# Causal mask for the differential-attention scores: seeding the PSUM score banks from ScalarE instead of adding the mask by matmul

A Trainium2 kernel in raw Bass, reviewed for correctness before it was run.

## The reference

~~~python
import math
import jax, jax.numpy as jnp
from jax import lax
import numpy as np
D_MODEL = 2048
BATCH = 1
SEQ = 256
DEPTH = 2
MEM_LEN = 256
MEM_HEADS = 4
MEM_HEAD_DIM = 128
MEM_WIDTH = MEM_HEADS * MEM_HEAD_DIM
MIX_WIDTH = D_MODEL - MEM_WIDTH
POOL_WINDOWS = (2, 4, 8, 16)
N_POOL_GROUPS = len(POOL_WINDOWS)
POOL_GROUP_DIM = MIX_WIDTH // N_POOL_GROUPS
DIFF_HEADS = 12
DIFF_QK_DIM = 64
DIFF_V_DIM = 2 * DIFF_QK_DIM
ROPE_DIM = DIFF_QK_DIM // 4
ROPE_THETA = 500000.0
Q_BLOCK = 128
D_FF = 5632
CONV_WIDTH = 3
LN_EPS = 1e-5
RMS_EPS = 1e-6
DEEPNORM_ALPHA = (2.0 * DEPTH) ** 0.25
DEEPNORM_BETA = (8.0 * DEPTH) ** -0.25
N_POOL_LAYERS = (DEPTH + 1) // 2
N_DIFF_LAYERS = DEPTH // 2
POOL_IN_WIDTH = MIX_WIDTH + MEM_WIDTH
DIFF_IN_WIDTH = 3 * MIX_WIDTH + MEM_WIDTH
kernel_name = 'hybrid_pool_diffattn_deepnorm'
def _layernorm(x, g, b):
    xf = x.astype(jnp.float32)
    mu = jnp.mean(xf, axis=-1, keepdims=True)
    var = jnp.mean(jnp.square(xf - mu), axis=-1, keepdims=True)
    y = (xf - mu) * lax.rsqrt(var + LN_EPS)
    return (y * g.astype(jnp.float32) + b.astype(jnp.float32)).astype(x.dtype)
def _rmsnorm(x, g):
    xf = x.astype(jnp.float32)
    y = xf * lax.rsqrt(jnp.mean(jnp.square(xf), axis=-1, keepdims=True) + RMS_EPS)
    return (y * g.astype(jnp.float32)).astype(x.dtype)
def _rotary(x, cos, sin):
    half = ROPE_DIM // 2
    x1 = x[..., :half]
    x2 = x[..., half:ROPE_DIM]
    return jnp.concatenate([x1 * cos - x2 * sin, x2 * cos + x1 * sin, x[..., ROPE_DIM:]], axis=-1)
def _pool_mixer(h, w_groups, scale):
    B, S, _ = h.shape
    hf = h.astype(jnp.float32).reshape(B, S, N_POOL_GROUPS, POOL_GROUP_DIM)
    csum = jnp.cumsum(hf, axis=1)
    t = jnp.arange(1, S + 1, dtype=jnp.float32)
    outs = []
    for g, w in enumerate(POOL_WINDOWS):
        cg = csum[:, :, g]
        lag = jnp.pad(cg, ((0, 0), (w, 0), (0, 0)))[:, :S]
        cnt = jnp.minimum(t, float(w))[None, :, None]
        outs.append((cg - lag) / cnt - hf[:, :, g])
    d = jnp.stack(outs, axis=2).astype(h.dtype)
    y = jnp.einsum('bsgc,gcd->bsgd', d, w_groups).reshape(B, S, MIX_WIDTH)
    return y * scale
def _diff_attention(q, k, v, lam):
    B, S = q.shape[:2]
    n_blk = S // Q_BLOCK
    scale = DIFF_QK_DIM ** -0.5
    qb = jnp.moveaxis(q.reshape(B, n_blk, Q_BLOCK, DIFF_HEADS, 2, DIFF_QK_DIM), 1, 0)
    starts = jnp.arange(n_blk, dtype=jnp.int32) * Q_BLOCK
    key_pos = jnp.arange(S, dtype=jnp.int32)
    def one_block(args):
        q_blk, start = args
        s = jnp.einsum('bqhcd,bkhcd->bhcqk', q_blk, k).astype(jnp.float32) * scale
        q_pos = start + jnp.arange(Q_BLOCK, dtype=jnp.int32)
        causal = key_pos[None, :] <= q_pos[:, None]
        s = jnp.where(causal, s, -jnp.inf)
        p = jax.nn.softmax(s, axis=-1)
        a = p[:, :, 0] - lam * p[:, :, 1]
        return jnp.einsum('bhqk,bkhd->bqhd', a.astype(v.dtype), v)
    o = lax.map(one_block, (qb, starts))
    return jnp.moveaxis(o, 0, 1).reshape(B, S, DIFF_HEADS, DIFF_V_DIM)
def _mem_attention(q_mem, mem, w_kv):
    B, S, _ = q_mem.shape
    q = q_mem.reshape(B, S, MEM_HEADS, MEM_HEAD_DIM)
    kv = mem @ w_kv
    k = kv[..., :MEM_WIDTH].reshape(B, MEM_LEN, MEM_HEADS, MEM_HEAD_DIM)
    v = kv[..., MEM_WIDTH:].reshape(B, MEM_LEN, MEM_HEADS, MEM_HEAD_DIM)
    s = jnp.einsum('bshd,bmhd->bhsm', q, k).astype(jnp.float32) * (MEM_HEAD_DIM ** -0.5)
    p = jax.nn.softmax(s, axis=-1)
    o = jnp.einsum('bhsm,bmhd->bshd', p.astype(v.dtype), v)
    return o.reshape(B, S, MEM_WIDTH)
def _conv_ffn(x, w_up, conv_w, conv_b, w_down):
    S = x.shape[1]
    h = x @ w_up
    hp = jnp.pad(h, ((0, 0), (CONV_WIDTH - 1, 0), (0, 0)))
    hc = conv_b + sum(conv_w[kk] * hp[:, kk:kk + S] for kk in range(CONV_WIDTH))
    gate = hc[..., :D_FF]
    up = hc[..., D_FF:]
    return (jax.nn.silu(gate) * up) @ w_down
def setup_inputs(seed: int = 0) -> dict:
    key = jax.random.key(seed)
    ks = jax.random.split(key, 24)
    def nrm(k, shape, scale):
        return jax.random.normal(k, shape, jnp.float32) * scale
    x = nrm(ks[0], (BATCH, SEQ, D_MODEL), 1.0)
    mem = nrm(ks[1], (BATCH, MEM_LEN, D_MODEL), 1.0)
    positions = jnp.broadcast_to(jnp.arange(SEQ, dtype=jnp.int32)[None, :], (BATCH, SEQ))
    pool_w_in = nrm(ks[2], (N_POOL_LAYERS, D_MODEL, POOL_IN_WIDTH), D_MODEL ** -0.5)
    pool_w = nrm(ks[3], (N_POOL_LAYERS, N_POOL_GROUPS, POOL_GROUP_DIM, POOL_GROUP_DIM), POOL_GROUP_DIM ** -0.5)
    pool_scale = 1.0 + nrm(ks[4], (N_POOL_LAYERS, MIX_WIDTH), 0.1)
    diff_w_in = nrm(ks[5], (N_DIFF_LAYERS, D_MODEL, DIFF_IN_WIDTH), D_MODEL ** -0.5)
    diff_lambda_q1 = nrm(ks[6], (N_DIFF_LAYERS, DIFF_QK_DIM), 0.1)
    diff_lambda_k1 = nrm(ks[7], (N_DIFF_LAYERS, DIFF_QK_DIM), 0.1)
    diff_lambda_q2 = nrm(ks[8], (N_DIFF_LAYERS, DIFF_QK_DIM), 0.1)
    diff_lambda_k2 = nrm(ks[9], (N_DIFF_LAYERS, DIFF_QK_DIM), 0.1)
    diff_subln_g = 1.0 + nrm(ks[10], (N_DIFF_LAYERS, DIFF_V_DIM), 0.02)
    mem_w_kv = nrm(ks[11], (DEPTH, D_MODEL, 2 * MEM_WIDTH), D_MODEL ** -0.5)
    w_out = nrm(ks[12], (DEPTH, D_MODEL, D_MODEL), DEEPNORM_BETA * D_MODEL ** -0.5)
    ln1_g = 1.0 + nrm(ks[13], (DEPTH, D_MODEL), 0.02)
    ln1_b = nrm(ks[14], (DEPTH, D_MODEL), 0.02)
    ffn_w_up = nrm(ks[15], (DEPTH, D_MODEL, 2 * D_FF), D_MODEL ** -0.5)
    ffn_conv_w = nrm(ks[16], (DEPTH, CONV_WIDTH, 2 * D_FF), CONV_WIDTH ** -0.5)
    ffn_conv_b = nrm(ks[17], (DEPTH, 2 * D_FF), 0.02)
    ffn_w_down = nrm(ks[18], (DEPTH, D_FF, D_MODEL), DEEPNORM_BETA * D_FF ** -0.5)
    ln2_g = 1.0 + nrm(ks[19], (DEPTH, D_MODEL), 0.02)
    ln2_b = nrm(ks[20], (DEPTH, D_MODEL), 0.02)
    return {'x': x, 'mem': mem, 'positions': positions,
            'pool_w_in': pool_w_in, 'pool_w': pool_w, 'pool_scale': pool_scale,
            'diff_w_in': diff_w_in, 'diff_lambda_q1': diff_lambda_q1, 'diff_lambda_k1': diff_lambda_k1,
            'diff_lambda_q2': diff_lambda_q2, 'diff_lambda_k2': diff_lambda_k2, 'diff_subln_g': diff_subln_g,
            'mem_w_kv': mem_w_kv, 'w_out': w_out, 'ln1_g': ln1_g, 'ln1_b': ln1_b,
            'ffn_w_up': ffn_w_up, 'ffn_conv_w': ffn_conv_w, 'ffn_conv_b': ffn_conv_b,
            'ffn_w_down': ffn_w_down, 'ln2_g': ln2_g, 'ln2_b': ln2_b}
def reference(x, mem, positions, pool_w_in, pool_w, pool_scale, diff_w_in, diff_lambda_q1,
              diff_lambda_k1, diff_lambda_q2, diff_lambda_k2, diff_subln_g, mem_w_kv, w_out,
              ln1_g, ln1_b, ffn_w_up, ffn_conv_w, ffn_conv_b, ffn_w_down, ln2_g, ln2_b):
    B, S, _ = x.shape
    inv_freq = ROPE_THETA ** (-jnp.arange(0, ROPE_DIM, 2, dtype=jnp.float32) / ROPE_DIM)
    ang = positions.astype(jnp.float32)[..., None] * inv_freq
    cos = jnp.cos(ang)[:, :, None, None, :].astype(x.dtype)
    sin = jnp.sin(ang)[:, :, None, None, :].astype(x.dtype)
    for i in range(DEPTH):
        j = i // 2
        if i % 2 == 0:
            h = x @ pool_w_in[j]
            mix = _pool_mixer(h[..., :MIX_WIDTH], pool_w[j], pool_scale[j])
            q_mem = h[..., MIX_WIDTH:]
        else:
            h = x @ diff_w_in[j]
            q = h[..., :MIX_WIDTH].reshape(B, S, DIFF_HEADS, 2, DIFF_QK_DIM)
            k = h[..., MIX_WIDTH:2 * MIX_WIDTH].reshape(B, S, DIFF_HEADS, 2, DIFF_QK_DIM)
            v = h[..., 2 * MIX_WIDTH:3 * MIX_WIDTH].reshape(B, S, DIFF_HEADS, DIFF_V_DIM)
            q_mem = h[..., 3 * MIX_WIDTH:]
            q = _rotary(q, cos, sin)
            k = _rotary(k, cos, sin)
            lam_init = 0.8 - 0.6 * math.exp(-0.3 * i)
            lam = (jnp.exp(jnp.sum(diff_lambda_q1[j].astype(jnp.float32) * diff_lambda_k1[j].astype(jnp.float32)))
                   - jnp.exp(jnp.sum(diff_lambda_q2[j].astype(jnp.float32) * diff_lambda_k2[j].astype(jnp.float32)))
                   + lam_init)
            o = _diff_attention(q, k, v, lam)
            mix = (_rmsnorm(o, diff_subln_g[j]) * (1.0 - lam_init)).reshape(B, S, MIX_WIDTH)
        mem_o = _mem_attention(q_mem, mem, mem_w_kv[i])
        y = jnp.concatenate([mix, mem_o], axis=-1) @ w_out[i]
        x = _layernorm(DEEPNORM_ALPHA * x + y, ln1_g[i], ln1_b[i])
        f = _conv_ffn(x, ffn_w_up[i], ffn_conv_w[i], ffn_conv_b[i], ffn_w_down[i])
        x = _layernorm(DEEPNORM_ALPHA * x + f, ln2_g[i], ln2_b[i])
    return x
_drawn_inputs = setup_inputs
def setup_inputs(seed=0):
    import zlib
    import numpy as np
    out = dict(_drawn_inputs(seed))
    spreads = {}
    factors = {'diff_lambda_q1': 200.0,
     'diff_lambda_k1': 3.535,
     'diff_lambda_k2': 77.971,
     'diff_subln_g': 23.081,
     'ffn_conv_b': 6.529}
    for name, (base, spread) in spreads.items():
        noise = np.random.default_rng([zlib.crc32(name.encode()), seed]).standard_normal(out[name].shape)
        drawn = base * np.exp(spread * noise) if base else spread * noise
        out[name] = __import__('jax').numpy.asarray(drawn.astype(out[name].dtype))
    for name, factor in factors.items():
        out[name] = (out[name] * factor).astype(out[name].dtype)
    return out
~~~

## The kernel before

This version passed the check below.

Parts that the change does not touch are left out, as marked.

~~~python
import math
from contextlib import ExitStack
import numpy as np
import concourse.bass as bass
from concourse import mybir
F32 = mybir.dt.float32
F32R = mybir.dt.float32r
I32 = mybir.dt.int32
ALU = mybir.AluOpType
ACT = mybir.ActivationFunctionType
AX = mybir.AxisListType
P = 128
DEPTH = 2
S = 256
TT = S // P
D = 2048
KT = D // P
MEM_HEADS = 4
MEM_W = 512
MIX = D - MEM_W
MIX_T = MIX // P
WINDOWS = (2, 4, 8, 16)
GROUP_T = MIX_T // len(WINDOWS)
DOUBLINGS = [w.bit_length() - 1 for w in WINDOWS]
POOL_STEPS = max(DOUBLINGS) + 2
HEADS = 12
QK = 64
ROPE_HALF = 8
ROPE_THETA = 500000.0
D_FF = 5632
FF_T = D_FF // P
CHUNK = 512
PIECE = 4
SLOTS = 4
HALVES = 2
APART, POOL_APART = 8, 24
SPLIT_MARGIN, MOVING_MARGIN, STATIONARY_MARGIN = 16, 48, 16
FF_CHUNKS = D_FF // CHUNK
DIFF_W = 3 * MIX + MEM_W
HALF = CHUNK // 2
LAST_BANK = (6, 7, 3)
HEAD_BANK = 2
GAP_BLANKS = 14
OUT_PARTS = ((0, slice(0, 1024)), (0, slice(1024, D))) + tuple((1, slice(q * CHUNK, (q + 1) * CHUNK)) for q in range(4))
ALPHA = (2.0 * DEPTH) ** 0.25
LN_EPS = 1e-5
RMS_EPS = 1e-6
LAM_INIT = 0.8 - 0.6 * math.exp(-0.3 * 1)
RSQRT_MAGIC, RSQRT_STEP, RSQRT_CENTRE = 1595932665.0, 0.703952253, 2.38924456
MASKED = -1e30
PAD = max(WINDOWS)
CONV_COLS = 2 * FF_T
LN_COL = 4 * CONV_COLS
SCALE_COL = LN_COL + 4 * KT
TABLE = SCALE_COL + MIX_T
POOL_ORDER = (3, 2, 1, 0)
DIFF_ORDER = (9, 0, 3, 1, 4, 6, 2, 5, 7, 8)
DIFF_LAST = DIFF_W // CHUNK - 1
POOL_W_PIECES = (2, 1, 0)
OUT_PIECES = ((3, 2, 1, 0), (3, 0, 1, 2))
POOL_KT = [PIECE * p + j for p in POOL_W_PIECES for j in range(PIECE)]
POOL_ENDS = [[f(POOL_KT.index(kt) for kt in range(GROUP_T * g, GROUP_T * g + GROUP_T)) for f in (min, max)] for g in range(4)]
POOL_BANK = (3, 2, 7, 6, 5, 4)
QK_PAIRS = [(w, half) for w in DIFF_ORDER if w == 9 or w < 6 for half in range(2)]
QK_SLOT = [4 * DIFF_ORDER.index(w) + 5 + half for w, half in QK_PAIRS]
ROTATED = {w: n + 1 for n, w in enumerate(w for w in DIFF_ORDER if w < 6)}
SCORE_SLOT = [4 * DIFF_ORDER.index(3 + h // 4) + 7 + h % 4 for h in range(HEADS)]
VALUE_AT = [(25, 2), (26, 2), (28, 2), (29, 2), (36, 2), (36, 3), (37, 2), (37, 3), (40, 1), (40, 1), (40, 2), (40, 2)]
SQUARE_AT = [(27, 2), (28, 2), (30, 2), (31, 2), (37, 2), (37, 3), (38, 2), (38, 3), (41, 1), (41, 2), (41, 2), (41, 3)]
MEM_SLOT = (5, 8)
MEM_PARTS = ((0, 1), (1, 2), (2, 4), (4, 6), (6, 8), (8, 12), (12, 16))
SINGLES = 2 * PIECE
NORM_AT = ((32, 2), (40, 2), (42, 0))
MIX_BANKED_AT = ((38, 0), (38, 1), (40, 3), (41, 0), (42, 1), (42, 2))
MIX_SCALE_AT = ((39, 1), (39, 2), (41, 1), (41, 2), (43, 0), (43, 1))
MIX_HI_AT = ((39, 2), (39, 3), (41, 2), (42, 0), (43, 0), (43, 1))
MIX_LO_AT = ((39, 3), (40, 0), (41, 3), (42, 1), (43, 1), (43, 2))
MIX_BANK = (0, 1, 4, 5, 2, 3)
# ... lines 79 to 117 left out
def build(nc, a):
    ctx = ExitStack()
    def sb(name, shape, dt=F32, stack=ctx):
        return stack.enter_context(nc.sbuf_tensor(name, shape, dt))
    def sem(name):
        return ctx.enter_context(nc.semaphore(name))
# ... lines 124 to 140 left out
    _, _, kvbuf, qmT0, _, memT, mem_raw, x_raw = region("memory", [
        split_x, margin, ("kv", [P, 8, 512], F32), ("qmT", [P, MEM_HEADS, S], F32), ("moving_margin", [P, MOVING_MARGIN], F32), ("memT", [P, KT, 2, S], F32R),
        ("mem", [P, KT, S], F32), ("x", [P, KT, S], F32)])
    _, _, _, _, _, dT, pool_h, pool_a, pool_b, probs0, _, pool_hi2, pool_lo2 = region("pool", [
        split_x, margin, ("kv", [P, 8, 512], F32), ("qmT", [P, MEM_HEADS, S], F32), ("moving_margin", [P, MOVING_MARGIN], F32), ("dT", [P, MIX_T, 2, S], F32R),
        ("h", [P, 4, PAD + S], F32), ("a", [P, 4, PAD + S], F32), ("b", [P, 4, PAD + S], F32),
        ("probs", [P, 2, TT, S], F32), ("apart", [P, POOL_APART], F32)] + [(f"w_{x}", [P, 2, CHUNK], F32R) for x in ("hi", "lo")])
    _, _, h_tok, qkT, qmT1, kv1, probs1, scores, square, rot = region("diff", [
        split_x, margin, ("h_tok", [P, TT, DIFF_W], F32), ("qkT", [P, HEADS, 2 * S], F32), ("qmT", [P, MEM_HEADS, S], F32),
        ("kv", [P, 4, 512], F32), ("probs", [P, 2, TT, S], F32),
        ("scores", [P, TT, 2, S], F32), ("square", [P, 2 * TT, P], F32), ("rot", [P, 4, 128], F32)])
    held_split = [(f"w_{x}", [P, PIECE, CHUNK], F32R) for x in ("hi", "lo")]
    apart = ("apart", [P, APART], F32)
    pair_split = [(f"w_{x}", [P, 2, CHUNK], F32R) for x in ("hi", "lo")]
    _, _, _, _, up_hi2, up_lo2, _, up_hi, up_lo = region("up_head", [
        split_x, margin, ("act", [P, FF_T - 2 * PIECE - 5, 2, S], F32R), apart] + [("pair_" + n, shape, dt) for n, shape, dt in pair_split] + [
        ("rest", [P, 2 * S - APART], F32)] + held_split)
    _, _, _, kv_hi2, kv_lo2 = region("kv_head", [split_x, margin, apart] + pair_split)
    _, _, diff_hi, diff_lo = region("diff_head", [split_x, margin] + held_split)
    out_gb, _, last_hi, last_lo = region("last", [("gb", [P, 2, D], F32), margin] + held_split)
    sb("regions", [P, (KT + FF_T) * 2 * S + STATIONARY_MARGIN])
    table = sb("table", [P, DEPTH, TABLE])
    ident = sb("ident", [P, P])
    mask = sb("mask", [P, P])
    ident_r = sb("ident_r", [P, P], F32R)
    mask_r = sb("mask_r", [P, P], F32R)
    stats = sb("stats", [P, TT, 8, 6])
    mean_var = sb("mean_var", [P, TT, 2])
    rs1 = sb("rs1", [P, TT, 4])
    rs_v = sb("rs_v", [P, TT, HEADS])
    rs_y = sb("rs_y", [P, TT, HEADS])
    rs_t = sb("rs_t", [P, TT, HEADS])
    rs_u = sb("rs_u", [P, TT, HEADS])
    mx = sb("mx", [P, 16])
    sums = sb("sums", [P, 16])
    recip = sb("recip", [P, HEADS, TT, 2])
    fold = sb("fold", [P, TT])
    lam_in = sb("lam_in", [P, 4, QK])
    lam = sb("lam", [P, 4])
    subln = sb("subln", [P, 1])
    steps16 = sb("steps16", [P, PAD], I32)
    pool_fix = sb("pool_fix", [P, len(WINDOWS), PAD])
    pos_i = sb("pos_i", [P, TT], I32)
    trig = sb("trig", [P, 7, TT, ROPE_HALF])
    acc = ctx.enter_context(nc.psum_tensor("acc", [P, 8, 512], F32))
    kv1_dram = nc.dram_tensor("kv1_dram", [P, 4, 512], F32, kind="Internal").ap()
    qmT = (qmT0, qmT1)
# ... lines 188 to 232 left out
    table_loaded, small_loaded = sem("table_loaded"), sem("small_loaded")
    zeroed, ident_made, steps_made, pads_made = sem("zeroed"), sem("ident_made"), sem("steps_made"), sem("pads_made")
    rounded, blank_made = sem("rounded"), sem("blank_made")
    pool_evacuated, pool_diffed, dT_hi, dT_made = sem("pool_evacuated"), sem("pool_diffed"), sem("dT_hi"), sem("dT_made")
    qm_evacuated = sem("qm_evacuated")
# ... lines 238 to 245 left out
    split = {s: sem(f"{s}_split") for s in stages}
    head_banked, head_hi, head_made = sem("head_banked"), sem("head_hi"), sem("head_made")
    mem_scored = [sem(f"mem_scored{l}") for l in range(2)]
    mem_shifted = [sem(f"mem_shifted{l}") for l in range(2)]
    mem_exped = [sem(f"mem_exped{l}") for l in range(2)]
    mem_probs = [sem(f"mem_probs{l}") for l in range(2)]
    mem_pT = [sem(f"mem_pT{l}") for l in range(2)]
    mem_pT_copied = [sem(f"mem_pT_copied{l}") for l in range(2)]
    mem_o_made = [sem(f"mem_o_made{l}") for l in range(2)]
    mem_o_copied = [sem(f"mem_o_copied{l}") for l in range(2)]
    z_made = [[sem(f"z_made{l}{n}") for n in range(2)] for l in range(2)]
    tokens0_summed, tokens1_half = sem("tokens0_summed"), sem("tokens1_half")
    gb_loaded, gb_free = sem("gb_loaded"), sem("gb_free")
    tap_now = [[sem(f"tap_now{l}{s}") for s in range(2)] for l in range(2)]
    conv_made = [[sem(f"conv_made{l}{s}") for s in range(2)] for l in range(2)]
    silu_made = [sem(f"silu_made{l}") for l in range(2)]
    product_made = [sem(f"product_made{l}") for l in range(2)]
    act_hi = [sem(f"act_hi{l}") for l in range(2)]
    act_made = [sem(f"act_made{l}") for l in range(2)]
    h_evacuated = sem("h_evacuated")
    trig_arg, trig_made = sem("trig_arg"), sem("trig_made")
    lam_sum, lam_exp = sem("lam_sum"), sem("lam_exp")
    rotated, qk_banked, qk_copied = sem("rotated"), sem("qk_banked"), sem("qk_copied")
    scored, shifted, exped, mixed = sem("scored"), sem("shifted"), sem("exped"), sem("mixed")
    att_T, att_copied, o_made, squared = sem("att_T"), sem("att_copied"), sem("o_made"), sem("squared")
    o_normed = sem("o_normed")
    out_made, out_stored = sem("out_made"), sem("out_stored")
    block = ctx.enter_context(nc.Block())
    @block.sync
    def _(sp):
        def load_piece(st, c, k, w, col, piece=None):
            free = st.slot_split(c, k)
            if not (isinstance(free, int) and free <= 0):
                sp.wait_ge(lo_made, free)
            r = (k if piece is None else piece) * PIECE * P
            src = w[r:r + PIECE * P, bass.ds(col, st.width)].rearrange("(j p) n -> p j n", p=P)
            dst = raw[:, k % SLOTS, :].rearrange("p (j n) -> p j n", n=CHUNK)[:, :, 0:st.width]
            sp.dma_start(dst, src).then_inc(piece_loaded[k % SLOTS], 16)
        def load_chunk(st, c, w, col, pieces=None):
            for k in range(st.pieces):
                load_piece(st, c, k, w, col, pieces[k] if pieces else None)
        def load_rows(l, n, n_ln, c):
            sp.wait_ge(gb_free, 4 * n_ln + 1 + c)
            for i, name in enumerate((f"ln{n + 1}_g", f"ln{n + 1}_b")):
                sp.dma_start(gb[:, i, :], a[name][l:l + 1, bass.ds(c * CHUNK, CHUNK)].broadcast_to([P, CHUNK])).then_inc(gb_loaded, 16)
        def load_mem(i):
            lo, hi = MEM_PARTS[i]
# ... lines 293 to 308 left out
        for i, name in enumerate(("diff_lambda_q1", "diff_lambda_q2", "diff_lambda_k1", "diff_lambda_k2")):
            sp.dma_start(lam_in[:, i, :], a[name][0:1, :].broadcast_to([P, QK])).then_inc(small_loaded, 16)
        sp.dma_start(subln[:, :], a["diff_subln_g"].rearrange("a p -> p a")).then_inc(small_loaded, 16)
        for t in range(TT):
# ... lines 313 to 322 left out
        for l in range(DEPTH):
# ... lines 324 to 335 left out
            def load_pair(g):
                load_chunk(s_up[l], 2 * g, a["ffn_w_up"][l], g * CHUNK)
                load_chunk(s_up[l], 2 * g + 1, a["ffn_w_up"][l], g * CHUNK + D_FF)
            with nc.sync.Fori(0, 4) as g:
                load_pair(g)
                load_rows(l, 0, 2 * l, g)
            with nc.sync.Fori(4, FF_CHUNKS) as g:
                load_pair(g)
            load_chunk(s_down[l], 0, a["ffn_w_down"][l], 0)
            if l == 1:
                sp.wait_ge(granule_used, s_up[1].used(2 * FF_CHUNKS - 1))
                for i, name in enumerate(("ln2_g", "ln2_b")):
                    sp.dma_start(out_gb[:, i, :], a[name][1:2, :].broadcast_to([P, D])).then_inc(out_gb_loaded, 16)
            with nc.sync.Fori(1, 4) as c:
                load_chunk(s_down[l], c, a["ffn_w_down"][l], c * CHUNK)
        out_rows = a["out"][0].rearrange("(t p) n -> p t n", p=P)
        for n, (t, cols) in enumerate(OUT_PARTS):
            sp.wait_ge(out_made, n + 1)
            sp.dma_start(out_rows[:, t, cols], x_tok[:, t, cols]).then_inc(out_stored, 16)
        sp.wait_ge(out_stored, 16 * len(OUT_PARTS))
    @block.gpsimd
    def _(pool):
        nc.gpsimd.memset(ident[:, :], 0.0).then_inc(zeroed, 1)
        nc.gpsimd.memset(mask[:, :], 0.0).then_inc(zeroed, 1)
        pool.wait_ge(zeroed, 2)
        nc.gpsimd.affine_select(out=ident[:, :], in_=ident[:, :], compare_op=ALU.not_equal, fill=1.0,
                                base=0, pattern=[[-1, P]], channel_multiplier=1).then_inc(ident_made, 1)
        nc.gpsimd.affine_select(out=mask[:, :], in_=mask[:, :], compare_op=ALU.is_ge, fill=MASKED,
                                base=0, pattern=[[-1, P]], channel_multiplier=1).then_inc(ident_made, 1)
        nc.gpsimd.iota(steps16[:, :], pattern=[[1, PAD]], base=1, channel_multiplier=0).then_inc(steps_made, 1)
        nc.gpsimd.memset(gb[:, :, :], 0.0).then_inc(gb_free, 1)
        pool.wait_ge(granule_used, s_kv.used(3))
        nc.gpsimd.memset(pool_h[:, :, 0:PAD], 0.0).then_inc(pads_made, 1)
    @block.scalar
    def _(act_e):
        def hi_granule(st, c, k, j):
            if j == 0:
                act_e.wait_ge(piece_loaded[k % SLOTS], st.loaded(c, k))
            hi, _ = split_place(st, c, k, j)
            free = st.split_free(c, k, j)
            if st in split_head and isinstance(c, int) and (c, k) == (0, 0) or st in s_up and apart_at(st, c, k, j):
                free = s_down0.granule(3, 2, 0) if st is s_diff else s_out[0 if st is s_up0 else 1].used(0)
            if st is s_down1 and isinstance(c, int) and (c, k) == (3, st.pieces - 1):
                free = s_up1.used(2 * FF_CHUNKS - 1)
            if not (isinstance(free, int) and free <= 0):
                act_e.wait_ge(granule_used, free)
            nc.scalar.activation(hi, raw[:, k % SLOTS, j * CHUNK:j * CHUNK + st.width],
                                 ACT.Copy).then_inc(hi_made, 1)
        def hi_piece(st, c, k):
            for j in range(PIECE):
                hi_granule(st, c, k, j)
        def split_hi(stage, b, dst, kt0, src, before=0):
# ... lines 388 to 390 left out
            else:
                act_e.wait_ge(banked[stage], b + 1)
            nc.scalar.activation(dst[:, kt0:kt0 + 2, 0, :], two(src), ACT.Copy).then_inc(hi_split[stage], 1)
        def first_chunk(st, l, n):
            stage, x = f"ln{n + 1}_{l}", normed_x[n]
# ... lines 396 to 428 left out
        def mem_pT_out(l, h):
            act_e.wait_ge(mem_pT[l], h + 1)
            nc.scalar.activation(probs[l][:, h % 2, :, :], two(acc[:, 6, :]), ACT.Copy).then_inc(mem_pT_copied[l], 1)
        def mem_o_out(l, h):
            act_e.wait_ge(mem_o_made[l], h + 1)
            nc.scalar.activation(qmT[l][:, h, :], acc[:, 7, 0:S], ACT.Copy).then_inc(mem_o_copied[l], 1)
        def mem_o_hi(l, b):
            act_e.wait_ge(mem_o_copied[l], 2 * b + 2)
            nc.scalar.activation(x_rows[:, MIX_T + 2 * b:MIX_T + 2 * b + 2, 0, :], qmT[l][:, 2 * b:2 * b + 2, :],
                                 ACT.Copy).then_inc(hi_split[f"mem_o{l}"], 1)
        def mem_beside(l, n, j, first):
            for h in range(MEM_HEADS):
# ... lines 441 to 464 left out
        def act_hi_part(l, b, g):
            act_e.wait_ge(product_made[l], g * 2 + (b + 1))
            nc.scalar.activation(act[:, bass.ds(g * 4 + 2 * b, 2), 0, :], two(conv[:, 1, b, :]), ACT.Copy).then_inc(act_hi[l], 1)
        def kv_out(c):
            act_e.wait_ge(granule_used, s_kv.used(c))
            b = 2 * (c % 2)
            nc.scalar.activation(kvbuf[:, 2 * c:2 * c + 2, :], acc[:, b:b + 2, :], ACT.Copy).then_inc(kv_evacuated, 1)
        def mem_hi(lo, hi):
            for part, loaded in zip(MEM_PARTS, mem_loaded):
                if part[0] == lo:
                    act_e.wait_ge(loaded, 16)
            nc.scalar.activation(memT[:, lo:hi, 0, :], mem_raw[:, lo:hi, :], ACT.Copy).then_inc(hi_split["mem"], 1)
        def x_hi(b):
            if b % 2 == 0:
                act_e.wait_ge(x_loaded[b // 2], 16)
            nc.scalar.activation(xT[:, 2 * b:2 * b + 2, 0, :], x_raw[:, 2 * b:2 * b + 2, :], ACT.Copy).then_inc(hi_split["x"], 1)
        for n in range(16):
            c, k = n // 4, n % 4
            for j in range(PIECE):
                i = PIECE * n + j
                if i < 2:
                    mem_hi(i, i + 1)
                elif i < KT and i % 2 == 0:
                    mem_hi(i, i + 2)
                if i < SINGLES:
                    act_e.wait_ge(granule_loaded[i], 16)
                    nc.scalar.activation(w_hi[:, s_kv.split_at(k, j), :], raw[:, k, j * CHUNK:(j + 1) * CHUNK], ACT.Copy).then_inc(hi_made, 1)
                else:
                    hi_granule(s_kv, c, k, j)
                if 8 <= n and j == 1:
                    x_hi(n - 8)
                if c > 0 and k == 0 and j == 3:
                    kv_out(c - 1)
                if (n, j) == (13, 0):
                    act_e.wait_ge(ident_made, 2)
                    nc.scalar.activation(ident_r[:, :], ident[:, :], ACT.Copy).then_inc(rounded, 1)
                    nc.scalar.activation(mask_r[:, :], mask[:, :], ACT.Copy).then_inc(rounded, 1)
                if (n, j) == (15, 1):
                    act_e.wait_ge(trig_arg, 1)
                    nc.scalar.activation(trig[:, 0:2, :, :].rearrange("p a t n -> p (a t n)"),
                                         trig[:, 2:4, :, :].rearrange("p a t n -> p (a t n)"), ACT.Sin).then_inc(trig_made, 1)
        def pool_out(c):
            act_e.wait_ge(granule_used, s_pool_in.used(c))
            if c > 1:
                act_e.wait_ge(dT_made, c - 1)
            b = 2 * (c % 2)
            nc.scalar.activation(pool_h[:, :, PAD:PAD + S], acc[:, b:b + 2, :].rearrange("p b (k s) -> p (b k) s", k=2),
                                 ACT.Copy).then_inc(pool_evacuated, 1)
        def dT_hi_part(c):
            act_e.wait_ge(pool_diffed, c)
            kt = 4 * POOL_ORDER[c]
            nc.scalar.activation(dT[:, kt:kt + 4, 0, :], pool_h[:, :, PAD:PAD + S], ACT.Copy).then_inc(dT_hi, 1)
        for n in range(16):
            c, k = n // 4, n % 4
            for j in range(PIECE):
                hi_granule(s_pool_in, c, k, j)
                mem_beside(0, n, j, MEM_SLOT[0])
                if (k, j) == (0, 3):
                    if c == 0:
                        kv_out(3)
                    elif c == 1:
                        act_e.wait_ge(granule_used, s_pool_in.used(0))
                        nc.scalar.activation(qmT0[:, :, :], acc[:, 0:2, :].rearrange("p b (k s) -> p (b k) s", k=2),
                                             ACT.Copy).then_inc(qm_evacuated, 1)
                    else:
                        pool_out(c - 1)
# ... lines 531 to 545 left out
        for l in range(DEPTH):
# ... lines 547 to 553 left out
            else:
                def h_out(c):
                    act_e.wait_ge(granule_used, s_diff.used(c))
                    b, col = 2 * (c % 2), DIFF_ORDER[c] * CHUNK
                    nc.scalar.activation(h_tok[:, :, col:col + CHUNK], acc[:, b:b + 2, :], ACT.Copy).then_inc(h_evacuated, 1)
                def qk_out(i):
                    act_e.wait_ge(qk_banked, i + 1)
                    w, half = QK_PAIRS[i]
                    if w == 9:
                        nc.scalar.activation(qmT1[:, 2 * half:2 * half + 2, :], two(acc[:, 6, :]), ACT.Copy).then_inc(qk_copied, 1)
                    else:
                        h, is_key = 4 * (w % 3) + 2 * half, w // 3
                        nc.scalar.activation(qkT[:, h:h + 2, is_key * S:(is_key + 1) * S], two(acc[:, 6, :]), ACT.Copy,
                                             scale=1.0 if is_key else float(QK) ** -0.5).then_inc(qk_copied, 1)
                def head_exp(h):
                    act_e.wait_ge(shifted, h + 1)
                    if h > 0:
                        act_e.wait_ge(att_T, h)
                    for t in range(TT):
                        for m in range(2):
                            i = 2 * t + m
                            keys = slice(t * P, t * P + (t + 1) * P)
                            ins = nc.scalar.activation(scores[:, t, m, 0:(t + 1) * P], acc[:, 4 + m, keys], ACT.Exp,
                                                       bias=mx[:, i:i + 1], accum_out=sums[:, i:i + 1])
                    ins.then_inc(exped, 1)
                def att_out(h):
                    act_e.wait_ge(att_T, h + 1)
                    nc.scalar.activation(qkT[:, h, P:4 * P], acc[:, 6, P:4 * P], ACT.Copy).then_inc(att_copied, 1)
                def o_out(h):
                    bank_of = acc[:, value_bank(h), :].rearrange("p (h t n) -> p h t n", h=2, t=TT)
                    if h % 2 == 0:
                        act_e.wait_ge(o_made, h + 2)
                        act_e.wait_ge(squared, 2 * h)
                        nc.scalar.activation(h_tok[:, :, h * P:(h + 2) * P].rearrange("p t (h n) -> p h t n", h=2), bank_of, ACT.Copy)
                    for t in range(TT):
                        nc.scalar.activation(square[:, 2 * (h % 2) + t, :], bank_of[:, h % 2, t, :], ACT.Square, scale=recip[:, h, t, 0:1],
                                             accum_out=rs_v[:, t, h:h + 1]).then_inc(squared, 1)
                def beside(n, j):
                    mem_beside(1, n, j, MEM_SLOT[1])
                    if (n % 4, j) == (0, 3) and n > 0:
                        h_out(n // 4 - 1)
                    for i in range(len(QK_PAIRS)):
                        if (n, j) == (QK_SLOT[i] + 1, 3):
                            qk_out(i)
                    for h in range(HEADS):
                        if (n, j) == (SCORE_SLOT[h] + 1, 0):
                            head_exp(h)
                        if (n, j) == (SCORE_SLOT[h] + 2, 1):
                            att_out(h)
# ... lines 603 to 664 left out
    def _(dve):
# ... lines 666 to 793 left out
        def resid_affine(l, n, n_ln, c, i):
            x = x_tok[:, :, bass.ds(c * CHUNK, CHUNK)]
            row = gb[:, i:i + 1, :].broadcast_to([P, TT, CHUNK])
            if i == 0:
                dve.wait_ge(banked[f"ln{n + 1}_{l}"], KT // 2)
# ... lines 799 to 918 left out
        def pool_step(f, n, g, i):
# ... lines 920 to 927 left out
            if i == doublings:
                first = src[:, fs, PAD:2 * PAD]
                order.then(nc.vector.tensor_tensor(first, first, pool_fix[:, g:g + 1, :].broadcast_to([P, n, PAD]), ALU.mult))
            if i == doublings + 1:
                ins = nc.vector.scalar_tensor_tensor(pool_h[:, fs, PAD:PAD + S], src[:, fs, PAD:PAD + S], 1.0 / WINDOWS[g],
# ... lines 933 to 988 left out
        for l in range(DEPTH):
# ... lines 990 to 1005 left out
            else:
                def rotate(c):
# ... lines 1008 to 1015 left out
                    shape = [P, TT, CHUNK // QK, ROPE_HALF]
                    cos = trig[:, 0, :, :].rearrange("p t (a n) -> p t a n", a=1).broadcast_to(shape)
                    sin = trig[:, 1, :, :].rearrange("p t (a n) -> p t a n", a=1).broadcast_to(shape)
                    tmp = [rot[:, i, :].rearrange("p (t h n) -> p t h n", t=TT, n=ROPE_HALF) for i in range(4)]
                    order.then(nc.vector.tensor_tensor(tmp[0], x1, cos, ALU.mult))
# ... lines 1021 to 1025 left out
                def head_max(h):
                    dve.wait_ge(scored, h + 1)
                    if h > 0:
                        dve.wait_ge(exped, h)
                    for t in range(TT):
                        ins = nc.vector.tensor_reduce(mx[:, 2 * t:2 * t + 2], acc[:, 4:6, t * P:t * P + (t + 1) * P], AX.X, ALU.max, negate=True)
                    ins.then_inc(shifted, 1)
                def head_mix(h):
                    dve.wait_ge(exped, h + 1)
                    order.done(nc.vector.reciprocal(recip[:, h, :, :], sums[:, 0:4].rearrange("p (t m) -> p t m", m=2)))
                    for t in range(TT):
# ... lines 1037 to 1039 left out
                    for t in range(TT):
                        keys = slice(0, (t + 1) * P)
                        ins = nc.vector.scalar_tensor_tensor(scores[:, t, 0, keys], scores[:, t, 1, keys], fold[:, t:t + 1],
                                                             scores[:, t, 0, keys], ALU.mult, ALU.add)
                    ins.then_inc(mixed, 1)
                def norm_heads(h0):
                    dve.wait_ge(squared, 2 * (h0 + 4))
# ... lines 1047 to 1051 left out
                    for t in range(TT):
                        o = h_tok[:, t, h0 * P:(h0 + 4) * P].rearrange("p (h n) -> p h n", n=P)
                        r = rs_y[:, t, h0:h0 + 4].rearrange("p (h a) -> p h a", a=1).broadcast_to([P, 4, P])
                        ins = nc.vector.tensor_tensor(o, o, r, ALU.mult)
                        ins.then_inc(o_normed, 1)
                def beside(n, j):
# ... lines 1058 to 1061 left out
                    if (n % 4, j) == (1, 0) and c > 0 and DIFF_ORDER[c] < 6:
                        rotate(c)
                    for h in range(HEADS):
                        if (n, j) == (SCORE_SLOT[h], 3):
                            head_max(h)
# ... lines 1067 to 1123 left out
            ffn_up(0)
            loop(1, 5, 9, lambda g: ffn_pair(g, True))
            loop(5, FF_CHUNKS, 8, lambda g: ffn_pair(g, False))
            last = FF_CHUNKS - 1
            lo_piece(s_down[l], 0, 0)
# ... lines 1129 to 1169 left out
    def _(pe):
        def product3(out, w, x, start, stop):
            pe.matmul(out, w[0], x[0], start=start, stop=False, skip_group_check=True)
            pe.matmul(out, w[0], x[1], start=False, stop=False, skip_group_check=True)
            return pe.matmul(out, w[1], x[0], start=False, stop=stop, skip_group_check=True)
        def features_granule(st, c, k, j, src, bank0):
            kt = PIECE * k + j
# ... lines 1177 to 1183 left out
        def features_head(st, n_ln):
# ... lines 1185 to 1188 left out
            for f in range(4):
                fs = slice(f * P, (f + 1) * P)
                pe.matmul(outs[f], hi[:, fs], xT[:, 0, 0, :], start=f % 2 == 0, stop=False, skip_group_check=True)
                pe.matmul(outs[f], lo[:, fs], xT[:, 0, 0, :], start=False, stop=False, skip_group_check=True)
            pe.wait_ge(head_made, n_ln + 1)
            for f in range(4):
                fs = slice(f * P, (f + 1) * P)
                ins = pe.matmul(outs[f], hi[:, fs], xT[:, 0, 1, :], start=False, stop=False, skip_group_check=True)
            ins.then_inc(granule_used, 1)
        def tokens_granule(st, c, k, j, src, bank0, piece=None):
# ... lines 1199 to 1206 left out
        def tokens_head(st, n_ln):
# ... lines 1208 to 1210 left out
            for t in range(TT):
                ts = slice(t * P, (t + 1) * P)
                pe.matmul(acc[:, t, :], x_rows[:, 0, 0, ts], hi, start=True, stop=False, skip_group_check=True)
                pe.matmul(acc[:, t, :], x_rows[:, 0, 0, ts], lo, start=False, stop=False, skip_group_check=True)
            pe.wait_ge(head_made, n_ln + 1)
            for t in range(TT):
                ins = pe.matmul(acc[:, t, :], x_rows[:, 0, 1, t * P:(t + 1) * P], hi, start=False, stop=False, skip_group_check=True)
            ins.then_inc(granule_used, 1)
        def features_chunk(st, c, src, bank0):
# ... lines 1220 to 1264 left out
        def blanks(count):
            for _ in range(count):
                pe.matmul(acc[:, 0, 0:P], ident[:, :], ident[:, :], start=True, stop=True)
        def normed_ahead(l, n, kt):
            stage, i, z = f"ln{n + 1}_{l}", kt // 2, z_made[l][n]
# ... lines 1270 to 1295 left out
        def mem_beside(l, n, j, first):
            q, kvb, pr = qmT[l], kv[l], probs[l]
            for h in range(MEM_HEADS):
                if (n, j) == (first + h, 0):
                    if h == 0:
                        if l == 0:
                            pe.wait_ge(ident_made, 2)
                            pe.wait_ge(qm_evacuated, 1)
                            pe.wait_ge(kv_evacuated, 2)
# ... lines 1305 to 1309 left out
                    for t in range(TT):
                        ins = pe.matmul(acc[:, 4 + h % 2, t * S:(t + 1) * S], q[:, h, t * P:(t + 1) * P],
                                        kvb[:, h // 2, (h % 2) * S:(h % 2 + 1) * S], start=True, stop=True)
                    ins.then_inc(mem_scored[l], 1)
                if (n, j) == (first + h + 1, 1):
# ... lines 1315 to 1331 left out
        for _ in range(8):
            pe.matmul(acc[:, 7, 0:P], conv[:, 0, 0, 0:P], conv[:, 0, 0, 0:P], start=True, stop=True)
        for n in range(16):
            c, k = n // 4, n % 4
# ... lines 1336 to 1380 left out
        for l in range(DEPTH):
# ... lines 1382 to 1390 left out
            else:
                def value(h):
                    pe.wait_ge(att_copied, h + 1)
                    b = value_bank(h)
                    for t in range(TT):
                        for m in range(t + 1):
                            v = h_tok[:, m, 2 * MIX + h * P:2 * MIX + (h + 1) * P]
                            ins = pe.matmul(acc[:, b, (h % 2) * S + t * P:(h % 2) * S + (t + 1) * P],
                                            qkT[:, h, (t + 1 + m) * P:(t + 2 + m) * P], v, start=m == 0, stop=m == t)
                    ins.then_inc(o_made, 1)
                def bank6_free(n, j):
                    for copied, before in ((qk_copied, sum((s, 3) < (n, j) for s in QK_SLOT)),
                                           (att_copied, sum((s + 1, 1) < (n, j) for s in SCORE_SLOT)),
                                           (mem_pT_copied[1], sum((MEM_SLOT[1] + h + 1, 1) < (n, j) for h in range(MEM_HEADS)))):
                        if before > 0:
                            pe.wait_ge(copied, before)
                def beside(n, j):
                    mem_beside(1, n, j, MEM_SLOT[1])
                    for h in range(HEADS):
                        if (n, j) == (SCORE_SLOT[h], 0):
                            pe.wait_ge(qk_copied, QK_PAIRS.index((3 + h // 4, h % 4 // 2)) + 1)
                            if h == 0:
                                pe.wait_ge(rounded, 2)
                                pe.wait_ge(mem_exped[1], MEM_HEADS)
                            if h > 0:
                                pe.wait_ge(exped, h)
                            for m in range(2):
                                mp = slice(m * QK, (m + 1) * QK)
                                for t in range(TT):
                                    pe.matmul(acc[:, 4 + m, t * P:t * P + (t + 1) * P], qkT[mp, h, t * P:(t + 1) * P],
                                              qkT[mp, h, S:S + (t + 1) * P], start=t == 0, stop=False, skip_group_check=True)
                            for m in range(2):
                                for t in range(TT):
                                    ins = pe.matmul(acc[:, 4 + m, 2 * t * P:(2 * t + 1) * P], ident_r[:, :], mask_r[:, :],
                                                    start=False, stop=True, skip_group_check=True)
                            ins.then_inc(scored, 1)
                        if (n, j) == (SCORE_SLOT[h] + 1, 1):
                            pe.wait_ge(mixed, h + 1)
                            bank6_free(n, j)
                            for t in range(TT):
                                for m in range(t + 1):
                                    ins = pe.transpose(acc[:, 6, (t + 1 + m) * P:(t + 2 + m) * P], scores[:, t, 0, m * P:(m + 1) * P], ident[:, :])
                            ins.then_inc(att_T, 1)
                        if (n, j) == VALUE_AT[h]:
                            if h % 4 == 0:
                                pe.wait_ge(h_evacuated, DIFF_ORDER.index(6 + h // 4) + 1)
                            if h == 0:
                                pe.wait_ge(mem_o_copied[1], MEM_HEADS)
                            if 0 < h < 10 and h % 2 == 0:
                                pe.wait_ge(squared, 2 * h)
                            if h == 10:
                                pe.wait_ge(att_copied, HEADS)
                            value(h)
                    for i in range(MIX_T // 2):
                        if (n, j) == MIX_BANKED_AT[i]:
                            if i == 0:
                                pe.wait_ge(h_evacuated, DIFF_LAST)
                            if i == 2:
                                pe.wait_ge(exped, HEADS)
                            pe.wait_ge(o_normed, 2 * (i // 2) + 2)
                            transpose_bank("diff_mix", i, MIX_BANK[i], h_tok, 2 * i)
# ... lines 1452 to 1507 left out
_INS = ["table", "x", "x_T", "mem_T", "positions", "pool_w_in", "pool_w", "diff_w_in", "diff_lambda_q1", "diff_lambda_k1",
        "diff_lambda_q2", "diff_lambda_k2", "diff_subln_g", "mem_w_kv", "w_out", "ln1_g", "ln1_b", "ffn_w_up",
        "ffn_w_down", "ln2_g", "ln2_b"]
def kernel(**inputs):
    import concourse.bacc as bacc
    from concourse.bass_utils import run_bass_kernel_spmd
    nc = bacc.Bacc("TRN2", target_bir_lowering=False, num_devices=1, dynamic_dma_scratch_size=1024)
    arrays, args = {}, {}
    columns = [inputs["ffn_conv_w"], inputs["ffn_conv_b"][:, None], inputs["ln1_g"][:, None], inputs["ln1_b"][:, None],
# ... lines 1517 to 1521 left out
    for name in _INS:
        v = np.ascontiguousarray(laid_out[name])
        arrays[f"in_{name}"] = v
        args[name] = nc.dram_tensor(f"in_{name}", v.shape, mybir.dt.from_np(v.dtype), kind="ExternalInput").ap()
    args["out"] = nc.dram_tensor("out_0", (1, S, D), F32, kind="ExternalOutput").ap()
# ... lines 1527 to 1530 left out
~~~

## The change

Each head's scores used to get the causal mask from four extra matmuls of `ident_r` against `mask_r`. Now only head 0 does that. For every later head, ScalarE copies a three-block mask (triangle, zeros, triangle) into banks 4 and 5 as soon as it has finished the previous head's exponentials, and the score matmuls accumulate onto it with `start=False`. This takes four matmuls per head off TensorE's stream, at the cost of one ScalarE copy per head.

~~~diff
--- before.py
+++ after.py
@@ -160,9 +160,9 @@
     out_gb, _, last_hi, last_lo = region("last", [("gb", [P, 2, D], F32), margin] + held_split)
     sb("regions", [P, (KT + FF_T) * 2 * S + STATIONARY_MARGIN])
     table = sb("table", [P, DEPTH, TABLE])
     ident = sb("ident", [P, P])
-    mask = sb("mask", [P, P])
+    mask = sb("mask", [P, 3, P])
     ident_r = sb("ident_r", [P, P], F32R)
     mask_r = sb("mask_r", [P, P], F32R)
     stats = sb("stats", [P, TT, 8, 6])
     mean_var = sb("mean_var", [P, TT, 2])
@@ -265,9 +265,9 @@
     h_evacuated = sem("h_evacuated")
     trig_arg, trig_made = sem("trig_arg"), sem("trig_made")
     lam_sum, lam_exp = sem("lam_sum"), sem("lam_exp")
     rotated, qk_banked, qk_copied = sem("rotated"), sem("qk_banked"), sem("qk_copied")
-    scored, shifted, exped, mixed = sem("scored"), sem("shifted"), sem("exped"), sem("mixed")
+    scored, shifted, exped, mixed, masked = sem("scored"), sem("shifted"), sem("exped"), sem("mixed"), sem("masked")
     att_T, att_copied, o_made, squared = sem("att_T"), sem("att_copied"), sem("o_made"), sem("squared")
     o_normed = sem("o_normed")
     out_made, out_stored = sem("out_made"), sem("out_stored")
     block = ctx.enter_context(nc.Block())
@@ -355,14 +355,16 @@
         sp.wait_ge(out_stored, 16 * len(OUT_PARTS))
     @block.gpsimd
     def _(pool):
         nc.gpsimd.memset(ident[:, :], 0.0).then_inc(zeroed, 1)
-        nc.gpsimd.memset(mask[:, :], 0.0).then_inc(zeroed, 1)
+        nc.gpsimd.memset(mask[:, :, :], 0.0).then_inc(zeroed, 1)
         pool.wait_ge(zeroed, 2)
         nc.gpsimd.affine_select(out=ident[:, :], in_=ident[:, :], compare_op=ALU.not_equal, fill=1.0,
                                 base=0, pattern=[[-1, P]], channel_multiplier=1).then_inc(ident_made, 1)
-        nc.gpsimd.affine_select(out=mask[:, :], in_=mask[:, :], compare_op=ALU.is_ge, fill=MASKED,
-                                base=0, pattern=[[-1, P]], channel_multiplier=1).then_inc(ident_made, 1)
+        for t in (0, 2):
+            ins = nc.gpsimd.affine_select(out=mask[:, t, :], in_=mask[:, t, :], compare_op=ALU.is_ge, fill=MASKED,
+                                          base=0, pattern=[[-1, P]], channel_multiplier=1)
+        ins.then_inc(ident_made, 1)
         nc.gpsimd.iota(steps16[:, :], pattern=[[1, PAD]], base=1, channel_multiplier=0).then_inc(steps_made, 1)
         nc.gpsimd.memset(gb[:, :, :], 0.0).then_inc(gb_free, 1)
         pool.wait_ge(granule_used, s_kv.used(3))
         nc.gpsimd.memset(pool_h[:, :, 0:PAD], 0.0).then_inc(pads_made, 1)
@@ -497,9 +499,9 @@
                     kv_out(c - 1)
                 if (n, j) == (13, 0):
                     act_e.wait_ge(ident_made, 2)
                     nc.scalar.activation(ident_r[:, :], ident[:, :], ACT.Copy).then_inc(rounded, 1)
-                    nc.scalar.activation(mask_r[:, :], mask[:, :], ACT.Copy).then_inc(rounded, 1)
+                    nc.scalar.activation(mask_r[:, :], mask[:, 0, :], ACT.Copy).then_inc(rounded, 1)
                 if (n, j) == (15, 1):
                     act_e.wait_ge(trig_arg, 1)
                     nc.scalar.activation(trig[:, 0:2, :, :].rearrange("p a t n -> p (a t n)"),
                                          trig[:, 2:4, :, :].rearrange("p a t n -> p (a t n)"), ACT.Sin).then_inc(trig_made, 1)
@@ -575,8 +577,11 @@
                             keys = slice(t * P, t * P + (t + 1) * P)
                             ins = nc.scalar.activation(scores[:, t, m, 0:(t + 1) * P], acc[:, 4 + m, keys], ACT.Exp,
                                                        bias=mx[:, i:i + 1], accum_out=sums[:, i:i + 1])
                     ins.then_inc(exped, 1)
+                    if h < HEADS - 1:
+                        next_mask = mask[:, :, :].rearrange("p (a t) n -> p a (t n)", a=1).broadcast_to([P, 2, 3 * P])
+                        nc.scalar.activation(acc[:, 4:6, 0:3 * P], next_mask, ACT.Copy).then_inc(masked, 1)
                 def att_out(h):
                     act_e.wait_ge(att_T, h + 1)
                     nc.scalar.activation(qkT[:, h, P:4 * P], acc[:, 6, P:4 * P], ACT.Copy).then_inc(att_copied, 1)
                 def o_out(h):
@@ -1412,18 +1417,19 @@
                             if h == 0:
                                 pe.wait_ge(rounded, 2)
                                 pe.wait_ge(mem_exped[1], MEM_HEADS)
                             if h > 0:
-                                pe.wait_ge(exped, h)
+                                pe.wait_ge(masked, h)
                             for m in range(2):
                                 mp = slice(m * QK, (m + 1) * QK)
                                 for t in range(TT):
-                                    pe.matmul(acc[:, 4 + m, t * P:t * P + (t + 1) * P], qkT[mp, h, t * P:(t + 1) * P],
-                                              qkT[mp, h, S:S + (t + 1) * P], start=t == 0, stop=False, skip_group_check=True)
-                            for m in range(2):
-                                for t in range(TT):
-                                    ins = pe.matmul(acc[:, 4 + m, 2 * t * P:(2 * t + 1) * P], ident_r[:, :], mask_r[:, :],
-                                                    start=False, stop=True, skip_group_check=True)
+                                    ins = pe.matmul(acc[:, 4 + m, t * P:t * P + (t + 1) * P], qkT[mp, h, t * P:(t + 1) * P],
+                                                    qkT[mp, h, S:S + (t + 1) * P], start=h == t == 0, stop=h > 0, skip_group_check=True)
+                            if h == 0:
+                                for m in range(2):
+                                    for t in range(TT):
+                                        ins = pe.matmul(acc[:, 4 + m, 2 * t * P:(2 * t + 1) * P], ident_r[:, :], mask_r[:, :],
+                                                        start=False, stop=True, skip_group_check=True)
                             ins.then_inc(scored, 1)
                         if (n, j) == (SCORE_SLOT[h] + 1, 1):
                             pe.wait_ge(mixed, h + 1)
                             bank6_free(n, j)
~~~

## The check

The check is the build for the chip, then a run in the instruction-level simulator with its race detector on. The run must end, and the outputs must be finite and agree with the reference within bounds. The ways it can end:

A. it passes
B. a data race: two accesses to the same memory (SBUF, PSUM or DRAM) that nothing orders, a PSUM bank conflict among them
C. a semaphore race: a wait that different increments can meet, or an increment or clear that is not ordered with a wait and can change what the wait sees
D. deadlock or hang: instructions wait on each other for ever, whether the build finds the cycle, the simulator stops, or the run times out
E. NaN or inf turns up in an output or on the way
F. wrong values: finite, but they differ from the reference by more than the check allows
G. a read of memory that was never written or still holds another tile's data, or an access out of bounds
H. the build refuses the kernel: no space, an operand or instruction that the hardware rules do not allow, or a check of the builder such as low-precision accumulation
I. the chip stops the program with an error

## The review, before the run

**Written-bits, the main risk.** On trn2, ScalarE writes neither set nor clear the bits. A matmul without start adds where the bit is set and overwrites where it is clear (Trainium skill, PSUM page). So columns 0:384 of banks 4 and 5 must keep their bits set from head 0 to head 11.
- `start=h == t == 0` is true only for h=0, t=0. It clears each bank and sets columns 0:128.
- The h=0, t=1 matmul finds clear bits in 128:384, overwrites there and sets them. The head 0 mask matmuls then add as before.
- No later score matmul has start set.

**Other users of banks 4 and 5.**
- `mem_beside(1, ...)` writes `acc[:, 4 + h % 2, ...]` with start at n=8..11. Head 0 scores at n=15, after `pe.wait_ge(mem_exped[1], MEM_HEADS)`.
- `SCORE_SLOT` is 15–18, 23–26, 35–38.
- The diff projection chunks (`h_out`) evacuate from banks 0–3. Query/key and attention transposes use bank 6.
- `value_bank` is not shown. One wait on `squared` per head pair, then `att_copied` at h=10, fits one reused bank followed by bank 6.
- `MIX_BANK` reaches bank 4 at (40,3), after `pe.wait_ge(exped, HEADS)`. `h < HEADS - 1` means no mask is written after head 11.

Nothing shown clears the bits in between.

**Layout.** t=0 uses columns 0:128, and t=1 uses 128:384 for keys 0..255. Triangle, zeros, triangle puts the triangles at 0 and 256, exactly where `2 * t * P` put them. The view goes [P,3,128] → [P,1,384] → [P,2,384], matching `acc[:, 4:6, 0:3 * P]`. The output is fp32, so the PSUM write dtype is legal.

**Ordering.**
- DVE's `head_max` read precedes the mask write, because ACT has waited `shifted, h + 1`.
- ACT's exponential reads precede the mask write in ACT's own order. This is write-after-read on one in-order engine with no semaphore between.
- The mask write precedes the next matmuls through `pe.wait_ge(masked, h)`. In-order ACT completion makes that cover the exponentials too, so replacing `exped` loses nothing.
- Successive mask writes are ordered through `masked`, `scored` and `shifted`.

**Counts.** `masked` rises once for heads 0..10, 11 in all. Head h waits for h, at most 11. The increment sits in the same `head_exp(h-1)` as the old `exped` increment and adds no wait, so there is no new cycle. `scored` still gets one increment per head: `ins` is the last mask matmul for h=0 and the last score matmul otherwise.

**GpSimd.** `zeroed` still reaches 2 before the selects. `ident_made` still reaches 2: identity once, and the last mask select once. The select on block 0 has no increment, but each core runs in order, so completion of the block 2 select covers it. ACT waited `ident_made, 2` at n=13, long before `head_exp` reads all three blocks. `mask_r` takes block 0, which holds the old data.

**Numerics.** Zero plus a score is exact. -1e30 plus a score remains about -1e30 and exponentiates to zero, as before. Copying the mask in fp32 is exact.

**Group checks.** Every score matmul has `skip_group_check=True`. The skill's PSUM page says the stop flag has no observable effect on the bits, so accumulating after a stopped group is sound.

**Space.** `mask` grows from 512 to 1536 bytes per partition. It is allocated after `regions`, so the overlaid views do not move. The full SBUF total cannot be summed from what is shown, and the kernel is evidently packed tightly. One more semaphore seems harmless.

**Least trust.** The new ACT copy into `acc[:, 4:6, 0:3 * P]`: it depends on written-bits surviving a ScalarE write, and on the race detector accepting an in-order write after reads by the same engine. The kernel's own-engine waits visible here guard reads after writes and writes after writes. In-order streaming makes the write-after-read case safe.

A 80%, B 6%, C 1%, D 1%, E 1%, F 5%, G 1%, H 5%, I 0%.

Forecast: A.

## The result

The version failed with a data race.

~~~text
RaceCondition: Single-core race (core 0)
WRITE(acc) without proper synchronization with prior op READ(acc) which is Activation instruction #1057, but this WRITE is only synchronized with Activation instructions through #1054.
Prior Instruction I-2466 : ACT Activation wait:S[shifted]>=1 out=[dt.float32@diff_scores_set:[[1024, 128], [1, 128]], dt.float32@sums_set:[[16, 128], [1, 1]]] in=[dt.float32@acc_set+2048:[[4096, 128], [1, 128]], dt.float32@mx_set:[[16, 128], [1, 1]], 1, 0] func=ActivationFunctionType.Exp 
Current Instruction I-2470 : ACT Activation out=[dt.float32@acc_set+2048:[[4096, 128], [512, 2], [1, 384]]] in=[dt.float32@mask_set:[[384, 128], [0, 2], [1, 384]], 0, 1, 0] func=ActivationFunctionType.Copy  update:S[masked]++1
~~~

## The repair

A later version passed the same check. Against the failing version:

~~~diff
--- before.py
+++ after.py
@@ -572,21 +572,22 @@
                     if h > 0:
                         act_e.wait_ge(att_T, h)
                     for t in range(TT):
                         for m in range(2):
                             i = 2 * t + m
                             keys = slice(t * P, t * P + (t + 1) * P)
                             ins = nc.scalar.activation(scores[:, t, m, 0:(t + 1) * P], acc[:, 4 + m, keys], ACT.Exp,
                                                        bias=mx[:, i:i + 1], accum_out=sums[:, i:i + 1])
                     ins.then_inc(exped, 1)
-                    if h < HEADS - 1:
-                        next_mask = mask[:, :, :].rearrange("p (a t) n -> p a (t n)", a=1).broadcast_to([P, 2, 3 * P])
-                        nc.scalar.activation(acc[:, 4:6, 0:3 * P], next_mask, ACT.Copy).then_inc(masked, 1)
+                def mask_next(h):
+                    act_e.wait_ge(exped, h + 1)
+                    both = mask[:, :, :].rearrange("p (a t) n -> p a (t n)", a=1).broadcast_to([P, 2, 3 * P])
+                    nc.scalar.activation(acc[:, 4:6, 0:3 * P], both, ACT.Copy).then_inc(masked, 1)
                 def att_out(h):
                     act_e.wait_ge(att_T, h + 1)
                     nc.scalar.activation(qkT[:, h, P:4 * P], acc[:, 6, P:4 * P], ACT.Copy).then_inc(att_copied, 1)
                 def o_out(h):
                     bank_of = acc[:, value_bank(h), :].rearrange("p (h t n) -> p h t n", h=2, t=TT)
                     if h % 2 == 0:
                         act_e.wait_ge(o_made, h + 2)
                         act_e.wait_ge(squared, 2 * h)
                         nc.scalar.activation(h_tok[:, :, h * P:(h + 2) * P].rearrange("p t (h n) -> p h t n", h=2), bank_of, ACT.Copy)
@@ -597,18 +598,20 @@
                     mem_beside(1, n, j, MEM_SLOT[1])
                     if (n % 4, j) == (0, 3) and n > 0:
                         h_out(n // 4 - 1)
                     for i in range(len(QK_PAIRS)):
                         if (n, j) == (QK_SLOT[i] + 1, 3):
                             qk_out(i)
                     for h in range(HEADS):
                         if (n, j) == (SCORE_SLOT[h] + 1, 0):
                             head_exp(h)
+                        if (n, j) == (SCORE_SLOT[h] + 1, 1) and h < HEADS - 1:
+                            mask_next(h)
                         if (n, j) == (SCORE_SLOT[h] + 2, 1):
                             att_out(h)
                         if (n, j) == SQUARE_AT[h]:
                             o_out(h)
                     for b in range(2):
                         if (n, j) == (38, b):
                             mem_o_hi(1, b)
                     for i in range(MIX_T // 2):
                         if (n, j) == MIX_HI_AT[i]:
~~~

## Which parts matter

Each of these was run through the same check:

- only the part of the repair at lines 581 to 583 (from `if h < HEADS - 1:`) of the failing version: deadlocked ("DeadlockException: Deadlock detected! / simulate(): machine quiescent with 33 timeline(s) still parked — deadlock: /   core 0 I-12523: parked on DeviceAcquire { device: Engine { engine: PE, component: WAIT_STAGE }, role: OTHER, parts: DeviceParts { mask: 65535, mode: 0 } }")

## Why

**The fault** is in `head_exp`. For each head, ScalarE issues four exponentials that read the score banks:
`nc.scalar.activation(scores[:, t, m, 0:(t + 1) * P], acc[:, 4 + m, keys], ACT.Exp,`
The last one carries `ins.then_inc(exped, 1)`. For every head but the last, the same engine then writes over those banks at once:
`nc.scalar.activation(acc[:, 4:6, 0:3 * P], next_mask, ACT.Copy).then_inc(masked, 1)`
No wait stands between the reads and the write. The only things placing one after the other are the engine and program order.

**Reading the message.** The prior instruction I-2466 waits for `S[shifted]>=1`, so it belongs to h=0. Its input is `acc_set+2048`, and 4 × 512 = 2048, so it starts at bank 4. It is 128 wide, and its `mx` and `sums` operands have no offset, so t=0 and m=0. It is the first of head 0's four exponentials.

The current instruction I-2470 writes `[512, 2], [1, 384]` from the same offset: banks 4 and 5, columns 0:384. Four exponentials numbered from I-2466 end at I-2469, so the copy is next. Its columns 0:128 of bank 4 are the bytes I-2466 read.

The tool says the write is synchronized only "with Activation instructions through #1054", while the read is #1057. Being on the same engine, with three instructions between, was not credited. Which earlier wait accounts for #1054 is not shown.

Here a completion increment on ScalarE does cover that engine's earlier instructions. The version before had `pe.wait_ge(exped, h)` ahead of matmuls that overwrite both banks, and only the last exponential increments `exped`. That version passed. What was missing is a wait for that increment on ScalarE itself.

**The repair.** The copy moves into `mask_next(h)`, which starts with `act_e.wait_ge(exped, h + 1)`. `exped` rises once per head, so value h+1 means head h's last exponential has completed, and the three before it. The bank write is then ordered after all four reads. This is a real semaphore order and does not merely hide the report. `pe.wait_ge(masked, h)` is unchanged and now carries the `exped` order on to TensorE.

The call at `(SCORE_SLOT[h] + 1, 1)` with `h < HEADS - 1` keeps 11 increments for the 11 waits. It sits one granule later than `head_exp`. That probably lets the exponentials finish first, so the wait costs little. The shift was never tested apart from the wait. Renaming `next_mask` to `both` has no bearing.

**The run of a part.** The definition alone, without the call, deadlocked. TensorE scores head 1 at `SCORE_SLOT[1]` = 16, j=0, after `pe.wait_ge(masked, h)` with h=1. In code order this comes before its transposes of head 0 at (16, 1). The only increment of `masked` is inside `mask_next`, which nothing calls. No holder exists, `masked` stays 0 and TensorE never passes. The message names the engine PE. So the call is necessary, but that run does not judge the new wait on its own.

**Smallest repair, not run:** keep the copy where it was and put `act_e.wait_ge(exped, h + 1)` before it.

The later version passed with the three-block mask, the `start=h == t == 0` scheme and the GpSimd selects unchanged. Those are not at fault in the simulator.

## On a chip

Nothing shown establishes harm on a chip. The Trainium skill's TensorE page calls ScalarE's queue strict FIFO, so the write should trail reads issued earlier and damage looks unlikely. The stale same-engine case its VectorE page reports is a read after a write, and no write after a read between two ScalarE instructions is reported there.

## The review in hindsight

The review found the exact pair: "This is write-after-read on one in-order engine with no semaphore between." It also named the new copy as the place to trust least, "on the race detector accepting an in-order write after reads by the same engine". It then closed the doubt with "In-order streaming makes the write-after-read case safe" and gave B only 6%.

That sentence argues about the datapath, but the check includes a race detector, and no line shown proves that the detector credits program order on ScalarE.

The visible code leaned the other way. ScalarE waits on its own increments in `act_e.wait_ge(mem_o_copied[l], 2 * b + 2)` and in `act_e.wait_ge(squared, 2 * h)`, and GpSimd does so in `pool.wait_ge(zeroed, 2)`. The review set these aside as covering only reads after writes and writes after writes. That distinction is accurate, but it left the unguarded case without a precedent in the visible code: no ScalarE write into `acc` is visible in the version before. An `exped` increment stood directly above the copy, and no ScalarE wait on it is visible. The review's readings of the written-bits, layout and counts agree with the later pass.

## What to carry to other kernels

When a change makes an engine overwrite memory that its own preceding instructions read, look for a wait on that engine between the last read and the write. Program order on one engine was not accepted here, even with three instructions between, while a version that waited on the last reader's existing increment, with the copy one granule later, was. When an increment moves into a helper, check that the helper is called as often as the waits need.
